# Two-layer trunk with conv-pool mixer, attention, gates and feed-forward blocks

A Trainium2 kernel in Tile, and a series of changes to it. Each change is traced through the code, then its result is given.

The kernel keeps the 512-token residual in four `r` tiles and runs a convolution and pooling mixer, a gate and a feed-forward block, then attention, a gate and a second feed-forward block. Matrix operands are split into a rounded `hi` and a remainder `lo`, and `mm3` adds three products in a PSUM bank. The class `Weights` streams the units listed in `order` through three `wraw` slots and seven `whi`/`wlo` slots; `take` hands them out in that sequence and `free` allows later splits. PSUM is shared by four `psa` and four `psb` tiles, and `pipeline` interleaves the tail of a product, normalisation, transposes and the next product. Data dependencies and slot releases order the engines, and `pin` adds written order in the attention phase.

## The inputs

The reference program's inputs, by name, type and shape:

~~~text
x: float32 [1, 512, 1024]
p: float32 [2, 1, 512, 256]
mix_w_in: float32 [1, 1024, 1536]
pool_w: float32 [1, 4, 128, 128]
pool_scale: float32 [1, 512]
conv_dw_w: float32 [1, 31, 512]
conv_dw_b: float32 [1, 512]
conv_ln_g: float32 [1, 512]
conv_ln_b: float32 [1, 512]
mix_w_out: float32 [1, 1024, 1024]
attn_w_qkv: float32 [1, 1024, 3072]
attn_rel_bias: float32 [1, 16, 513]
attn_w_o: float32 [1, 1024, 1024]
ln_mix_g: float32 [2, 1024]
ln_mix_b: float32 [2, 1024]
ffn_w_up: float32 [2, 1024, 5632]
ffn_dw_w: float32 [2, 3, 2816]
ffn_dw_b: float32 [2, 2816]
ffn_w_down: float32 [2, 2816, 1024]
ple_w_proj: float32 [2, 256, 1024]
ple_w_gate: float32 [2, 1024, 1024]
ple_b_gate: float32 [2, 1024]
ln_ffn_g: float32 [2, 1024]
ln_ffn_b: float32 [2, 1024]
~~~

## The kernel

This version passes the check below.

~~~python
from collections import deque
from itertools import chain
import concourse.bass as bass
import concourse.tile as tile
from concourse import mybir
from concourse.masks import make_identity
from concourse._compat import with_exitstack
F32 = mybir.dt.float32
F32R = mybir.dt.float32r
AF = mybir.ActivationFunctionType
ALU = mybir.AluOpType
PSUM = bass.MemoryType.PSUM
P = 128
S = 512
D = 1024
KD = D // P
NT = S // P
DFF = 2816
KF = DFF // P
HD = 64
NH = 16
NP = NH // 2
TAPS = 31
PAD = TAPS - 1
POOL_WINDOWS = (2, 4, 8, 16)
CHUNKS = (6, 8, 8)
NB = 7
NRAW = 3
TICK = (6, 4)
LAG = 2
WARM = 2
NOSYNC = mybir.DependencyInfo(mybir.DependencyClass.NoSync, mybir.DependencyReason.DATA)
ALPHA = 4.0 ** 0.25
EPS = 1e-5
NEG = -1e30
C_DW = 0
C_DWB = C_DW + 4 * TAPS
C_CG = C_DWB + 4
C_CB = C_CG + 4
C_PS = C_CB + 4
C_FW = C_PS + 4
C_FB = C_FW + 2 * KF * 3
C_RC = C_FB + 2 * KF
C_N = C_RC + 16 * len(POOL_WINDOWS)
@with_exitstack
def trunk(ctx, tc, x, xt, pt, cols, w_in, w_pool, w_mo, w_qk, w_v, w_o, relb, rows, w_up, w_dn, w_pp, w_pg, out):
    nc = tc.nc
    vec, act, pool, pe = nc.vector, nc.scalar, nc.gpsimd, nc.tensor
    const = ctx.enter_context(tc.tile_pool(name="const", bufs=1))
    bcp = ctx.enter_context(tc.tile_pool(name="bcp", bufs=1))
    big = ctx.enter_context(tc.tile_pool(name="big", bufs=1))
    wp = ctx.enter_context(tc.tile_pool(name="wp", bufs=NB))
    sm = ctx.enter_context(tc.tile_pool(name="sm", bufs=2))
    psp = ctx.enter_context(tc.tile_pool(name="psp", bufs=4, space=PSUM))
    def psa():
        return psp.tile([P, 512], F32, tag="a", name="psa")
    def psb():
        return psp.tile([P, 512], F32, tag="b", name="psb")
    def split_into(hi, lo, src, eng=vec):
        act.copy(hi, src)
        eng.tensor_tensor(lo, src, hi.bitcast(F32), op=ALU.subtract)
    def mm3(o, ah, al, bh, bl, first, last):
        pe.matmul(o, lhsT=ah, rhs=bh, start=first, stop=False)
        pe.matmul(o, lhsT=ah, rhs=bl, start=False, stop=False)
        pe.matmul(o, lhsT=al, rhs=bh, start=False, stop=last)
    mark = [0]
    def pin(engines):
        ins = nc.cur_bb.bb.instructions
        for eng in engines:
            prev = None
            for i in ins[mark[0] :]:
                if i.engine == eng.engine:
                    if prev is not None:
                        tc.add_manual_dep(i, prev.name, NOSYNC, reason="written order")
                    prev = i
        mark[0] = len(ins)
    order = [w_in[u] for u in range(8)] + [w_pp[0], w_pp[1], w_pool] + [w_mo[u] for u in range(8)]
    order += [w_pg[u] for u in range(8)]
    def ffn_order(i):
        f0 = 0
        for nk in CHUNKS:
            order.extend(w_up[i][u] for u in range(2 * f0, 2 * (f0 + nk)))
            for h in range(2):
                u0 = h * (KF // 2) + f0 // 2
                order.extend(w_dn[i][u] for u in range(u0, u0 + nk // 2))
            f0 += nk
    ffn_order(0)
    order += [w_v[u] for u in range(8)] + [w_qk[u] for u in range(2 * NP)] + [w_o[u] for u in range(8)]
    for h in range(2):
        order += [w_pg[8 + 4 * h + u] for u in range(4)] + [w_pp[2 + h]]
    ffn_order(1)
    class Weights:
        def __init__(self):
            self.raw, self.parts = [], []
            self.taken = self.freed = 0
            self.lag, self.auto, self.eng = 0, True, vec
        def piece(self, n, cuts):
            ap = order[n]
            if n == len(self.raw):
                self.raw.append((wp.tile([P, 1024], F32, tag="wraw", name="wraw", bufs=NRAW), ap.shape[-1]))
            c = slice((0, *cuts)[-2], min(cuts[-1], ap.shape[-1]))
            nc.sync.dma_start(self.raw[n][0][:, c], ap[:, c])
        def load(self, n):
            while len(self.raw) < min(n, len(order)):
                self.piece(len(self.raw), (1024,))
        def split(self, cuts=None):
            raw, n = self.raw[len(self.parts)]
            hi = wp.tile([P, 1024], F32R, tag="whi", name="whi")
            lo = wp.tile([P, 1024], F32R, tag="wlo", name="wlo")
            self.parts.append((hi, lo))
            c0 = 0
            for c1 in cuts or (n,):
                split_into(hi[:, c0:c1], lo[:, c0:c1], raw[:, c0:c1], self.eng)
                c0 = c1
                if cuts:
                    yield
        def pump(self, most=NB):
            n = min(len(order), self.freed + NB - self.lag, len(self.parts) + most)
            while len(self.parts) < n:
                self.load(len(self.parts) + NRAW)
                for _ in self.split():
                    pass
            self.load(len(self.parts) + NRAW)
        def take(self):
            self.taken += 1
            while len(self.parts) < self.taken:
                self.pump_one()
            return self.parts[self.taken - 1]
        def pump_one(self):
            assert len(self.parts) < self.freed + NB
            self.load(len(self.parts) + NRAW)
            for _ in self.split():
                pass
        def free(self):
            self.freed += 1
            if self.auto:
                self.pump()
    W = Weights()
    def fm_gen(o, a):
        hi, lo = W.take()
        for k in range(KD):
            c = slice(k * P, k * P + P)
            mm3(o, hi[:, c], lo[:, c], a[0][:, k, :], a[1][:, k, :], k == 0, k == KD - 1)
            if k == KD // 2 - 1:
                yield
        W.free()
    def fm_tile(a):
        o = psa()
        for _ in fm_gen(o, a):
            pass
        return o
    def tm_mm(o, t, unit, kk, a, k0, first, last):
        ts = slice(t * P, (t + 1) * P)
        c = slice(kk * 512, (kk + 1) * 512)
        ah, al = a(k0 + kk)
        mm3(o, ah[:, ts], al[:, ts], unit[0][:, c], unit[1][:, c], first, last)
    def of(pair):
        return lambda k: (pair[0][:, k, :], pair[1][:, k, :])
    def tm_units(o, a, ks, nk):
        unit = None
        for k in ks:
            if k % 2 == 0:
                unit = W.take()
            for t in range(NT):
                tm_mm(o[t], t, unit, k % 2, a, k - k % 2, k == 0, k == nk - 1)
            if k % 2:
                W.free()
            yield
    def tm_first(o, a, nk):
        unit = W.take()
        for t in range(NT):
            for k in range(2):
                tm_mm(o[t], t, unit, k, a, 0, k == 0, k == nk - 1)
            if t == NT - 1:
                W.free()
            if t % 2:
                yield
    def run(gen):
        for _ in gen:
            pass
    class ByToken:
        def __init__(self, a, nk, alloc):
            self.a, self.nk, self.alloc = a, nk, alloc
            self.units, self.o, self.done = None, {}, [0] * NT
        def rest(self, t):
            self.mm(t, range(self.done[t], self.nk))
        def mm(self, t, ks=None):
            if self.units is None:
                self.units = [W.take() for _ in range(self.nk // 2)]
            if t not in self.o:
                self.o[t] = self.alloc()
            for k in range(self.nk) if ks is None else ks:
                self.done[t] = k + 1
                tm_mm(self.o[t], t, self.units[k // 2], k % 2, self.a, k - k % 2, k == 0, k == self.nk - 1)
                if t == NT - 1 and k % 2:
                    W.free()
    def pipeline(acc, pre, tr, mm, ev):
        W.eng = pool
        acc(0)
        acc(1)
        pre(0)
        acc(2)
        pre(1)
        tr(0)
        W.auto = False
        acc(3)
        W.pump(2)
        pre(2)
        W.auto = True
        W.pump()
        tr(1)
        mm(0)
        pre(3)
        ev(0)
        tr(2)
        mm(1)
        ev(1)
        tr(3)
        mm(2)
        ev(2)
        W.eng = vec
        mm(3)
        ev(3)
    ident = const.tile([P, P], F32, name="ident")
    cst = const.tile([P, C_N], F32, name="cst")
    eps_t = const.tile([P, 1], F32, name="eps_t")
    nhalf = const.tile([P, 1], F32, name="nhalf")
    def col(i):
        return cst[:, i : i + 1]
    r = [const.tile([P, D], F32, name=f"r{t}") for t in range(NT)]
    A0 = (big.tile([P, 8, 512], F32R, name="a0h"), big.tile([P, 8, 512], F32R, name="a0l"))
    wa = big.tile([P, 4, D], F32, tag="a1h", name="wa")
    A1 = [None, big.tile([P, 8, 512], F32R, name="a1l")]
    def bcast_row(i, tag):
        t = bcp.tile([P, D], F32, tag=tag, name=tag)
        nc.sync.dma_start(t, rows[i : i + 1, :].broadcast_to([P, D]))
        return t
    H = (slice(0, 512), slice(512, 1024))
    class Norm:
        def __init__(self, row):
            self.g, self.b = bcast_row(row, "g"), bcast_row(row + 1, "b")
            self.st = [sm.tile([P, 2, 6], F32, tag="st", name="st", bufs=4) for _ in range(NT)]
        def stats(self, t, h):
            vec.bn_stats(self.st[t][:, h, :], r[t][:, H[h]])
        def moments(self, t):
            mv = sm.tile([P, 2], F32, tag="mv", name="mv")
            vec.bn_aggr(mv, self.st[t])
            ve = sm.tile([P, 1], F32, tag="ve", name="ve")
            vec.tensor_scalar(ve, mv[:, 1:2], EPS, None, op0=ALU.add)
            rs = sm.tile([P, 1], F32, tag="rs", name="rs")
            pool.tensor_tensor(rs, ve, nhalf, op=ALU.pow)
            return mv, rs
        def apply(self, t, mv, rs, h):
            c = H[h]
            vec.scalar_tensor_tensor(r[t][:, c], r[t][:, c], mv[:, 0:1], self.g[:, c], op0=ALU.subtract, op1=ALU.mult)
            vec.scalar_tensor_tensor(r[t][:, c], r[t][:, c], rs[:, 0:1], self.b[:, c], op0=ALU.mult, op1=ALU.add)
        def whole(self, t):
            mv, rs = self.moments(t)
            for h in range(2):
                self.apply(t, mv, rs, h)
    def transposed(t, dst):
        for h in range(2):
            p = psa()
            for f in range(4):
                pe.transpose(p[:, f * P : (f + 1) * P], r[t][:, h * 512 + f * P : h * 512 + (f + 1) * P], ident)
            dh = dst[0][:, 4 * h : 4 * h + 4, t * P : (t + 1) * P]
            dl = dst[1][:, 4 * h : 4 * h + 4, t * P : (t + 1) * P]
            split_into(dh, dl, p.rearrange("p (f c) -> p f c", f=4))
    def residual(t, h, o, scale):
        c = H[h]
        if scale:
            vec.scalar_tensor_tensor(r[t][:, c], r[t][:, c], ALPHA, o, op0=ALU.mult, op1=ALU.add)
        else:
            vec.tensor_tensor(r[t][:, c], r[t][:, c], o, op=ALU.add)
    class Gate:
        def __init__(self, h, bg, mp, tag, pp=None, pth=None):
            self.tag = tag
            self.h, self.bg, self.mp, self.pp, self.pth = h, bg, mp, pp, pth
            self.by = ByToken(of(A0), KD, psa)
            self.q, self.u = {}, None
        def mm(self, t):
            self.by.mm(t)
            if self.pp is None:
                if self.u is None:
                    self.u = W.take()
                self.q[t] = psb()
                for k in range(2):
                    tm_mm(self.q[t], t, self.u, k, of(self.pth), 0, k == 0, k == 1)
                if t == NT - 1:
                    W.free()
        def ev(self, t):
            c = H[self.h]
            s = self.mp.tile([P, 512], F32, tag=self.tag, name="gs", bufs=2)
            vec.tensor_tensor(s, self.by.o[t], self.bg[:, c], op=ALU.add)
            act.activation(s, s, AF.Sigmoid)
            q = self.q[t] if self.pp is None else self.pp[t][:, c]
            vec.tensor_tensor(s, s, q, op=ALU.mult)
            residual(t, self.h, s, True)
    def mix_to_gate(norm, by, gates):
        def pre(t):
            residual(t, 1, by.o[t], True)
            norm.stats(t, 1)
            norm.whole(t)
        pipeline(by.rest, pre, lambda t: transposed(t, A0), gates[0].mm, gates[0].ev)
        for t in range(NT):
            gates[1].mm(t)
            if t:
                gates[1].ev(t - 1)
        gates[1].ev(NT - 1)
    def feed_forward(i, nxt):
        with tc.tile_pool(name=f"ffn{i}", bufs=2, reuse_waits="tile") as fp:
            own = (fp.tile([P, 8, 512], F32R, name="hh", bufs=1), fp.tile([P, 8, 512], F32R, name="hl", bufs=1))
            norm = None
            f0 = 0
            for ci, nk in enumerate(CHUNKS):
                hh, hl = own if ci == 1 else A1
                for f in range(nk):
                    ft = f0 + f
                    pg = fm_tile(A0)
                    t = fp.tile([P, S], F32, tag="t", name="t", bufs=2)
                    wc = C_FW + (i * KF + ft) * 3
                    act.activation(t, pg, AF.Identity, bias=col(C_FB + i * KF + ft), scale=col(wc + 2))
                    vec.scalar_tensor_tensor(t[:, 1:], pg[:, : S - 1], col(wc + 1), t[:, 1:], op0=ALU.mult, op1=ALU.add)
                    vec.scalar_tensor_tensor(t[:, 2:], pg[:, : S - 2], col(wc), t[:, 2:], op0=ALU.mult, op1=ALU.add)
                    act.activation(t, t, AF.Gelu_apprx_tanh)
                    pv = fm_tile(A0)
                    hr = fp.tile([P, S], F32, tag="hr", name="hr", bufs=2)
                    vec.tensor_tensor(hr, t, pv, op=ALU.mult)
                    split_into(hh[:, f, :], hl[:, f, :], hr)
                f0 += nk
                a = of((hh, hl))
                o = [psb() for _ in range(NT)]
                run(tm_units(o, a, range(nk), nk))
                lastc = ci == len(CHUNKS) - 1
                if lastc:
                    norm = Norm(5 * i + 3)
                for t in range(NT):
                    residual(t, 0, o[t], False)
                    if lastc:
                        norm.stats(t, 0)
                if not lastc:
                    o = [psa() for _ in range(NT)]
                    run(tm_units(o, a, range(nk), nk))
                    for t in range(NT):
                        residual(t, 1, o[t], False)
                    continue
                by = ByToken(a, nk, psa)
                def pre(t):
                    residual(t, 1, by.o[t], False)
                    norm.stats(t, 1)
                    norm.whole(t)
                def final(t):
                    residual(t, 1, by.o[t], False)
                    norm.stats(t, 1)
                    mv, rs = norm.moments(t)
                    for h in range(2):
                        norm.apply(t, mv, rs, h)
                        nc.sync.dma_start(out[t * P : (t + 1) * P, H[h]], r[t][:, H[h]])
                if nxt:
                    pipeline(by.mm, pre, lambda t: transposed(t, A0), nxt.mm, nxt.ev)
                else:
                    for t in range(NT):
                        by.mm(t)
                        if t:
                            final(t - 1)
                    final(NT - 1)
    with tc.tile_pool(name="mix", bufs=1, reuse_waits="tile") as mp:
        xr = [mp.tile([P, D], F32, tag="pp", name="xr", bufs=4) for _ in range(4)]
        cuts = (256, 1024)
        W.piece(0, cuts[:1])
        nc.sync.dma_start(xr[0][:, H[0]], xt[0][:, H[0]])
        W.piece(1, cuts[:1])
        nc.sync.dma_start(xr[0][:, H[1]], xt[0][:, H[1]])
        W.piece(0, cuts)
        W.piece(1, cuts)
        for u in range(1, 4):
            nc.sync.dma_start(xr[u], xt[u])
        nc.sync.dma_start(cst, cols)
        W.load(3)
        vec.memset(eps_t, EPS)
        vec.memset(nhalf, -0.5)
        warm = mp.tile([P, S], F32, tag="sg", name="warm", bufs=2)
        vec.memset(warm, 0.0)
        act.activation(warm[:, :1], warm[:, :1], AF.Sigmoid)
        wps = psb()
        for n in range(WARM):
            pe.matmul(wps, lhsT=warm[:, :P], rhs=warm, start=True, stop=True)
        ones = mp.tile([P, P], F32, name="ones")
        pool.memset(ones, 1.0 / 512.0)
        glus = [mp.tile([P, PAD + S], F32, tag="glu", name="glu", bufs=4) for _ in range(4)]
        for g in glus:
            pool.memset(g[:, :PAD], 0.0)
        make_identity(nc, ident)
        bg, convs, hs = deque(), deque(), []
        def tap(on_pool):
            k, np_, nd, c, glu, h, acc = convs[0]
            w = col(C_DW + c * TAPS + k)
            src = glu[:, k : k + S]
            if on_pool:
                if np_ == 0:
                    act.activation(h, src, AF.Copy, scale=w)
                else:
                    pr = mp.tile([P, S], F32, tag="pr", name="pr", bufs=4)
                    act.activation(pr, src, AF.Copy, scale=w)
                    pool.tensor_tensor(h, h, pr, op=ALU.add)
                np_ += 1
            else:
                if nd == 0:
                    vec.tensor_scalar(acc, src, w, col(C_DWB + c), op0=ALU.mult, op1=ALU.add)
                else:
                    vec.scalar_tensor_tensor(acc, src, w, acc, op0=ALU.mult, op1=ALU.add)
                nd += 1
            convs[0] = (k + 1, np_, nd, c, glu, h, acc)
            if k + 1 == TAPS:
                convs.popleft()
                bg.append(lambda: vec.tensor_tensor(h, h, acc, op=ALU.add))
        def tick(n, m):
            for i in range(max(n, m)):
                if i < m and convs:
                    tap(True)
                if i < n:
                    if bg and (i % 2 == 0 or not convs):
                        bg.popleft()()
                    elif convs:
                        tap(False)
        def conv(c, pv, pg):
            sg = mp.tile([P, S], F32, tag="sg", name="sg", bufs=2)
            act.activation(sg, pg, AF.Sigmoid)
            glu = glus[c]
            vec.tensor_tensor(glu[:, PAD:], pv, sg, op=ALU.mult)
            h = mp.tile([P, S], F32, tag="h", name="h", bufs=4)
            hs.append(h)
            convs.append((0, 0, 0, c, glu, h, psb()))
        NW = len(POOL_WINDOWS)
        bands = mp.tile([P, NW, 256], F32R, name="bands")
        corr = [mp.tile([P, NW, 16], F32R, name=f"corr{e}") for e in range(2)]
        def make_bands():
            for g, win in enumerate(POOL_WINDOWS):
                m = mp.tile([P, 256], F32, tag="pm", name="pm", bufs=2)
                pool.memset(m, 1.0 / win)
                pool.affine_select(m, m, pattern=[[1, 256]], compare_op=ALU.is_ge, fill=0.0, base=0, channel_multiplier=-1)
                pool.affine_select(
                    m, m, pattern=[[-1, 256]], compare_op=ALU.is_ge, fill=0.0, base=win - 1, channel_multiplier=1
                )
                cm = mp.tile([P, 16], F32, tag="pc", name="pc", bufs=2)
                rc = cst[:, C_RC + 16 * g : C_RC + 16 * g + 16]
                vec.scalar_tensor_tensor(cm, rc, 1.0 / win, m[:, :16], op0=ALU.subtract, op1=ALU.mult)
                vec.tensor_scalar(cm, cm, float(win), None, op0=ALU.mult)
                split_into(corr[0][:, g, :], corr[1][:, g, :], cm)
                pool.affine_select(
                    m, m, pattern=[[1, 256]], compare_op=ALU.not_equal, fill=1.0 / win - 1.0, base=0, channel_multiplier=-1
                )
                act.copy(bands[:, g, :], m)
        am = (A1[1][:, 0:4, :], A1[1][:, 4:8, :])
        def group(t):
            ts = slice(t * P, (t + 1) * P)
            o = psa()
            ov = o.rearrange("p (u c) -> p u c", u=4)
            for k in range(KD):
                lhs = xr[k // 2][:, H[k % 2]][:, ts]
                pe.matmul(ov, lhsT=lhs, rhs=wa[:, :, k * P : (k + 1) * P], start=k == 0, stop=k == KD - 1)
            split_into(am[0][:, t, :], am[1][:, t, :], o)
        def window(g):
            o = psa()
            gs = slice(g * P, (g + 1) * P)
            for e in range(2):
                for t in (0, 2, 1, 3):
                    n = min(256, S - t * P)
                    lhs = am[e][:, t, gs]
                    pe.matmul(
                        o[:, t * P : t * P + n], lhsT=lhs, rhs=bands[:, g, :n], start=e == 0 and t == 0, stop=False
                    )
            for n, (e, c) in enumerate(((0, 0), (0, 1), (1, 0))):
                pe.matmul(o[:, :16], lhsT=am[e][:, 0, gs], rhs=corr[c][:, g, :], start=False, stop=n == 2)
            split_into(A1[0][:, g, :], A1[0][:, 4 + g, :], o)
        s0, s1 = W.split(cuts), W.split(cuts)
        o = [psa(), psa()]
        def x_split(k):
            c = H[k % 2]
            split_into(A0[0][:, k, :], A0[1][:, k, :], xr[k // 2][:, c])
        next(s0)
        x_split(0)
        next(s1)
        x_split(1)
        us = [W.take(), W.take()]
        for k in range(KD):
            c = slice(k * P, k * P + P)
            for i in range(2):
                mm3(o[i], us[i][0][:, c], us[i][1][:, c], A0[0][:, k, :], A0[1][:, k, :], k == 0, k == KD - 1)
            if k == 0:
                next(s0)
                next(s1)
            if k + 2 < KD:
                x_split(k + 2)
        W.lag, W.auto = LAG, False
        W.free()
        W.free()
        conv(0, *o)
        tick(4, 3)
        W.pump()
        for c in range(1, 4):
            pv = fm_tile(A0)
            tick(*TICK)
            W.pump()
            pg = fm_tile(A0)
            tick(*TICK)
            W.pump()
            conv(c, pv, pg)
            nc.sync.dma_start(wa[:, c, :], w_in[8 + c])
            if c == 1:
                nc.sync.dma_start(wa[:, 0, :], w_in[8])
        make_bands()
        for t in range(NT):
            nc.sync.dma_start(r[t], x[t * P : (t + 1) * P, :])
        for t in range(NT):
            group(t)
            tick(*TICK)
            W.pump()
        norm = Norm(0)
        pth = [mp.tile([P, 2, S], F32R, name=f"pth{e}") for e in range(2)]
        for k in range(2):
            raw = mp.tile([P, S], F32, tag="pr", name="ptr", bufs=4)
            nc.sync.dma_start(raw, pt[0][:, H[k]])
            split_into(pth[0][:, k, :], pth[1][:, k, :], raw)
        pp = [mp.tile([P, D], F32, tag="pp", name="pp", bufs=4) for _ in range(NT)]
        for h in range(2):
            u = W.take()
            for t in range(NT):
                o = psa()
                for k in range(2):
                    tm_mm(o, t, u, k, of(pth), 0, k == 0, k == 1)
                act.copy(pp[t][:, H[h]], o)
            W.free()
            tick(*TICK)
            W.pump()
            if h == 0:
                A1[0] = big.tile([P, 8, 512], F32R, tag="a1h", name="a1h")
                for g in range(NW):
                    window(g)
        W.auto = True
        while bg or convs:
            tick(2, 1)
        y = A1[:]
        wpl = W.take()
        for g in range(4):
            o = psa()
            gs = slice(g * P, (g + 1) * P)
            mm3(o, wpl[0][:, gs], wpl[1][:, gs], A1[0][:, g, :], A1[0][:, 4 + g, :], True, True)
            yh = y[0][:, g, :]
            act.activation(yh, o, AF.Copy, scale=col(C_PS + g))
            vec.scalar_tensor_tensor(y[1][:, g, :], o, col(C_PS + g), yh.bitcast(F32), op0=ALU.mult, op1=ALU.subtract)
        W.free()
        o = [psb() for _ in range(NT)]
        first = tm_units(o, of(y), range(KD), KD)
        pm = psa()
        for c in range(4):
            pe.matmul(pm, lhsT=ones, rhs=hs[c], start=c == 0, stop=c == 3)
        sqs = []
        for c in range(4):
            vec.tensor_tensor(hs[c], hs[c], pm, op=ALU.subtract)
            sq = mp.tile([P, S], F32, tag="pr", name="sq", bufs=4)
            act.activation(sq, hs[c], AF.Square)
            sqs.append(sq)
        next(first)
        next(first)
        pvr = psa()
        for t in range(NT):
            for c in range(4):
                pe.matmul(pvr[:, t : t + 1], lhsT=sqs[c][:, t * P : (t + 1) * P], rhs=ones[:, 0:1], start=c == 0, stop=c == 3)
        ve = sm.tile([P, NT], F32, tag="nm", name="ve4")
        vec.tensor_scalar(ve, pvr[:, :NT], EPS, None, op0=ALU.add)
        rs = sm.tile([P, NT], F32, tag="rc", name="rs4")
        pool.tensor_tensor(rs, ve, nhalf.broadcast_to([P, NT]), op=ALU.pow)
        next(first)
        dg = mp.tile([P, S], F32, tag="sg", name="dg", bufs=2)
        for t in range(NT):
            vec.tensor_scalar(dg[:, t * P : (t + 1) * P], ident, rs[:, t : t + 1], 512.0, op0=ALU.mult, op1=ALU.mult)
        rstd = psa()
        pe.matmul(rstd, lhsT=ones, rhs=dg, start=True, stop=True)
        next(first)
        for c in range(4):
            vec.tensor_tensor(hs[c], hs[c], rstd, op=ALU.mult)
            yb = mp.tile([P, S], F32, tag="pr", name="yb", bufs=4)
            act.activation(yb, hs[c], AF.Silu, bias=col(C_CB + c), scale=col(C_CG + c))
            split_into(y[0][:, 4 + c, :], y[1][:, 4 + c, :], yb)
        W.lag = 0
        run(first)
        for t in range(NT):
            residual(t, 0, o[t], True)
            norm.stats(t, 0)
        bgate = bcast_row(2, "bg")
        mix_to_gate(norm, ByToken(of(y), KD, psa), [Gate(h, bgate, mp, "sg", pp=pp) for h in range(2)])
    vv = [a.rearrange("p k c -> p (k c)").rearrange("p (t q e d) -> p t q e d", t=NT, q=4, e=4) for a in A1]
    def v_split(h, t, o):
        src = o.rearrange("p (q e d) -> p q e d", q=4, e=2)
        split_into(vv[h][:, t, :, 0:4:3, :], vv[h][:, t, :, 1:3, :], src)
    class V:
        by = ByToken(of(A0), KD, psa)
        mm = by.mm
        def ev(t):
            v_split(0, t, V.by.o[t])
    feed_forward(0, V)
    pin(())
    with tc.tile_pool(name="attn", bufs=1, reuse_waits="tile") as mp:
        o = [psb() for _ in range(NT)]
        run(tm_units(o, of(A0), range(KD), KD))
        for t in range(NT):
            v_split(1, t, o[t])
        qh, ql = ([mp.tile([P, S], F32R, name=f"q{n}{e}") for e in range(2)] for n in "hl")
        own = (slice(0, 64), slice(64, P))
        oth = own[::-1]
        for e in range(2):
            vec.memset(ql[e][oth[e], :].bitcast(F32), 0.0)
        ph, pl = (mp.tile([P, 1408], F32R, name=f"p{n}") for n in "hl")
        for a in (ph, pl):
            vec.memset(a[:, 896:1024].bitcast(F32), 0.0)
        at0 = mp.tile([P, 2, 4, S], F32R, name="at0")
        at1 = A1[0].rearrange("p (a k) c -> p a k c", a=2)
        def at(k):
            a = at0 if k < 4 else at1
            return a[:, 0, k % 4, :], a[:, 1, k % 4, :]
        kks = {}
        def project():
            for p in range(NP):
                o = psa()
                yield from fm_gen(o, A0)
                yield
                kk = kks[p] = [mp.tile([P, S], F32R, tag=f"kk{e}", name="kk", bufs=2) for e in range(2)]
                for e in range(2):
                    act.copy(kk[e][own[e], :], o[own[e], :])
                for e in range(2):
                    vec.tensor_tensor(kk[e][oth[e], :], o[own[e], :], kk[e][own[e], :].bitcast(F32), op=ALU.subtract)
                yield
                yield
                o = psa()
                yield from fm_gen(o, A0)
                yield
                for e in range(2):
                    act.activation(qh[e][own[e], :], o[own[e], :], AF.Copy, scale=0.125)
                act.activation(qh[0][oth[0], :], o[own[0], :], AF.Copy, scale=0.125)
                for e in range(2):
                    vec.scalar_tensor_tensor(ql[e][own[e], :], o[own[e], :], 0.125, qh[e][own[e], :].bitcast(F32), op0=ALU.mult, op1=ALU.subtract)
                yield
                act.activation(qh[1][oth[1], :], o[own[1], :], AF.Copy, scale=0.125)
                yield
        bts, ss = {}, {}
        SO = (0, 128, 384, 768)
        def load_bias(i):
            bt = bts[i] = mp.tile([P, S], F32, tag="bt", name="bt", bufs=2)
            nc.sync.dma_start(bt, relb[i])
            pool.memset(bt[:64, S - 64 :], NEG)
        def scores(i):
            p, e = divmod(i, 2)
            kk, bt = kks[p][e], bts[i]
            mx = sm.tile([P, NT], F32, tag="mx", name="mx")
            s = mp.tile([P, 1280], F32, tag="s", name="s", bufs=2)
            for bs in ((3,), (2,), (1, 0)):
                bank = psb()
                for b in bs:
                    o, nn = bank[:, 256 * (1 - b) :] if b < 2 else bank, max(P * (b + 1), 256)
                    qs = slice(P * b, P * b + P)
                    pe.matmul(o[:, :nn], lhsT=qh[e][:, qs], rhs=kk[:, :nn], start=True, stop=False)
                    pe.matmul(o[:, :nn], lhsT=ql[e][:, qs], rhs=kk[:, :nn], start=False, stop=True)
                for b in bs:
                    o, n = bank[:, 256 * (1 - b) :] if b < 2 else bank, P * (b + 1)
                    vec.tensor_tensor_reduce(s[:, SO[b] : SO[b] + n], o[:, :n], bt[:, S - n :], 1.0, -3.0e38, op0=ALU.add, op1=ALU.max, accum_out=mx[:, b : b + 1])
            nm = sm.tile([P, NT], F32, tag="nm", name="nm")
            vec.tensor_scalar(nm, mx, -1.0, None, op0=ALU.mult)
            ss[i] = (s, nm)
        def exps(i):
            s, nm = ss[i]
            sums = sm.tile([P, NT], F32, tag="sums", name="sums")
            for b in (3, 2, 1, 0):
                c = slice(SO[b], SO[b] + P * (b + 1))
                act.activation(s[:, c], s[:, c], AF.Exp, bias=nm[:, b : b + 1], accum_out=sums[:, b : b + 1])
            rc = sm.tile([P, NT], F32, tag="rc", name="rc")
            vec.reciprocal(rc, sums)
            for b in (3, 2, 1, 0):
                n = P * (b + 1)
                c = slice(SO[b], SO[b] + n)
                pool.tensor_tensor(s[:, c], s[:, c], rc[:, b : b + 1].broadcast_to([P, n]), op=ALU.mult)
        PO = (0, 512, 1152, 1024)
        def probs(i):
            s, _ = ss.pop(i)
            for js in ((0,), (1,), (3, 2)):
                bank = psb()
                n = 0
                for j in js:
                    for b in range(j, NT):
                        pe.transpose(bank[:, n : n + P], s[:, SO[b] + j * P : SO[b] + (j + 1) * P], ident)
                        n += P
                so = PO[js[0]]
                split_into(ph[:, so : so + n], pl[:, so : so + n], bank[:, :n])
        oos = {}
        def values(i):
            p, e = divmod(i, 2)
            if e == 0:
                oos[p] = mp.tile([P, S], F32, tag="oo", name="oo", bufs=1)
            oo = oos[p]
            o = psb()
            q, w = divmod(p, 4)
            for j in range(NT):
                lhs = vv[q][:, j, w, 2 * e : 2 * e + 2, :].rearrange("p a d -> p (a d)")
                q0, sl = min(j, 2) * P, slice(PO[j] - (P if j == 3 else 0), PO[j] + (NT - j) * P)
                pe.matmul(o[:, q0:], lhsT=lhs, rhs=ph[:, sl], start=j == 0, stop=False)
                pe.matmul(o[:, q0:], lhsT=lhs, rhs=pl[:, sl], start=False, stop=j == NT - 1)
            act.copy(oo[own[e], :], o[oth[e], :])
            vec.tensor_tensor(oo[own[e], :], o[own[e], :], oo[own[e], :], op=ALU.add)
            if e == 1:
                split_into(*at(p), oo)
        load_bias(0)
        proj = project()
        for _ in range(9):
            next(proj)
        wo0 = None
        wo = None
        norm = None
        def fill():
            nonlocal wo, wo0
            if wo is None:
                if next(proj, 0) != 0:
                    return
                wo0 = [psa() for _ in range(NT)]
                wo = chain(tm_first(wo0, at, KD), tm_units(wo0, at, range(2, KD), KD))
            next(wo)
        for i in range(NH + 1):
            if i + 1 < NH:
                load_bias(i + 1)
            if i < NH:
                scores(i)
            fill()
            if i:
                probs(i - 1)
            if wo is None:
                next(proj)
            if i < NH:
                exps(i)
            if wo is None:
                next(proj)
            fill()
            if i:
                values(i - 1)
            if i == 8:
                norm = Norm(5)
                bgate = bcast_row(7, "bg")
        by = ByToken(at, KD, psb)
        by.mm(0, range(KD - 1))
        run(wo)
        for t in range(NT):
            residual(t, 0, wo0[t], True)
            norm.stats(t, 0)
        pth = [ph[:, :D].rearrange("p (k t) -> p k t", k=2), pl[:, :D].rearrange("p (k t) -> p k t", k=2)]
        raw = mp.tile([P, D], F32, tag="s", name="ptr", bufs=2)
        nc.sync.dma_start(raw, pt[1])
        split_into(*pth, raw.rearrange("p (k t) -> p k t", k=2))
        mix_to_gate(norm, by, [Gate(h, bgate, mp, "bt", pth=pth) for h in range(2)])
        pin((pe, act, vec, pool))
    feed_forward(1, None)
def _fm(w, np):
    g = w.shape[1] // P
    return w.reshape(KD, P, g, P).transpose(2, 1, 0, 3).reshape(g, P, D)
def _tm(w, np):
    k, h = w.shape[0] // 256, w.shape[1] // 512
    w = w.reshape(k, 2, P, h, 512).transpose(3, 0, 2, 1, 4)
    return w.reshape(h * k, P, 1024)
def _pairs(a, b, np):
    k = a.shape[0]
    return np.stack([a.reshape(k, -1, P), b.reshape(k, -1, P)], axis=2).reshape(k, -1)
def kernel(**inputs):
    import numpy as np
    import concourse.bacc as bacc
    from concourse.bass_utils import run_bass_kernel_spmd
    v = {k: np.asarray(a) for k, a in inputs.items()}
    f = np.ascontiguousarray
    x = v["x"][0]
    w_in = v["mix_w_in"][0]
    win = np.concatenate([_pairs(w_in[:, 512:1024], w_in[:, 1024:], np), w_in[:, :512]], axis=1)
    qkv = v["attn_w_qkv"][0]
    rel = v["attn_rel_bias"][0]
    idx = np.minimum(384 + np.arange(P)[:, None] - np.arange(S)[None, :], 256) + 256
    def cols(a):
        n, c = a.shape
        return a.reshape(n, c // P, P).transpose(2, 1, 0).reshape(P, -1)
    pos = np.minimum(np.arange(1, 17, dtype=np.float32)[None, :], np.array(POOL_WINDOWS, np.float32)[:, None])
    rc = np.broadcast_to((np.float32(1) / pos).reshape(1, -1), (P, 64))
    cst = np.concatenate(
        [cols(v["conv_dw_w"][0])]
        + [cols(v[n]) for n in ("conv_dw_b", "conv_ln_g", "conv_ln_b", "pool_scale")]
        + [cols(v["ffn_dw_w"][i]) for i in range(2)]
        + [cols(v["ffn_dw_b"][i : i + 1]) for i in range(2)]
        + [rc.astype(np.float32)],
        axis=1,
    )
    rows = np.stack([v[n][i] for i in range(2) for n in ("ln_mix_g", "ln_mix_b", "ple_b_gate", "ln_ffn_g", "ln_ffn_b")])
    arrays = {
        "x": f(x),
        "xt": f(x.T.reshape(4, 2, P, S).transpose(0, 2, 1, 3).reshape(4, P, 1024)),
        "pt": f(v["p"][:, 0].transpose(0, 2, 1).reshape(2, 2, P, S).transpose(0, 2, 1, 3).reshape(2, P, 1024)),
        "cols": f(cst),
        "w_in": f(_fm(win, np)),
        "w_pool": f(v["pool_w"][0].transpose(1, 0, 2).reshape(P, 512)),
        "w_mo": f(_tm(v["mix_w_out"][0], np)),
        "w_qk": f(_fm(_pairs(qkv[:, D : 2 * D], qkv[:, :D], np), np)),
        "w_v": f(_tm(qkv[:, 2 * D :], np)),
        "w_o": f(_tm(v["attn_w_o"][0], np)),
        "relb": f(rel[:, idx]),
        "rows": f(rows),
        "w_up": f(np.stack([_fm(_pairs(w[:, :DFF], w[:, DFF:], np), np) for w in v["ffn_w_up"]])),
        "w_dn": f(np.stack([_tm(w, np) for w in v["ffn_w_down"]])),
        "w_pp": f(np.concatenate([_tm(w, np) for w in v["ple_w_proj"]])),
        "w_pg": f(np.concatenate([_tm(w, np) for w in v["ple_w_gate"]])),
    }
    nc = bacc.Bacc("TRN2", target_bir_lowering=False, num_devices=1, dynamic_dma_scratch_size=1024)
    arrays = {f"in_{k}": a for k, a in arrays.items()}
    args = [nc.dram_tensor(k, a.shape, mybir.dt.from_np(a.dtype), kind="ExternalInput").ap() for k, a in arrays.items()]
    args.append(nc.dram_tensor("out_0", (S, D), F32, kind="ExternalOutput").ap())
    with tile.TileContext(nc, schedule_with_timeline_sim=True) as tc:
        trunk(tc, *args)
    res = run_bass_kernel_spmd(nc, [arrays], core_ids=[0])
    return res.results[0]["out_0"].reshape(1, S, D)
~~~

## The check

Each version is built for the chip and then run in the instruction-level simulator with its race detector on. The run must end, and the outputs must be finite and agree with the reference within bounds. A version can fail by a data race (a PSUM bank conflict among them), a semaphore race, a deadlock, NaN or inf, wrong values, a read of memory that it has not written, or a refusal by the build. The simulator fills memory that was never written with NaN and refuses most reads of bytes that still belong to an earlier tile. Tile gives a tile its slot at its first write; tiles of one tag take their slots in the order in which the code first writes them, while other ready work may be reordered; a deadlock over slots is found when the kernel is built.

## Change 1, to the kernel above

~~~diff
--- before.py
+++ after.py
@@ -56,9 +56,9 @@
         return psp.tile([P, 512], F32, tag="a", name="psa")
     def psb():
         return psp.tile([P, 512], F32, tag="b", name="psb")
-    def split_into(hi, lo, src, eng=vec):
+    def split_into(hi, lo, src):
         act.copy(hi, src)
-        eng.tensor_tensor(lo, src, hi.bitcast(F32), op=ALU.subtract)
+        vec.tensor_tensor(lo, src, hi.bitcast(F32), op=ALU.subtract)
     def mm3(o, ah, al, bh, bl, first, last):
         pe.matmul(o, lhsT=ah, rhs=bh, start=first, stop=False)
         pe.matmul(o, lhsT=ah, rhs=bl, start=False, stop=False)
@@ -110,7 +110,7 @@
             self.parts.append((hi, lo))
             c0 = 0
             for c1 in cuts or (n,):
-                split_into(hi[:, c0:c1], lo[:, c0:c1], raw[:, c0:c1], self.eng)
+                split_into(hi[:, c0:c1], lo[:, c0:c1], raw[:, c0:c1])
                 c0 = c1
                 if cuts:
                     yield
@@ -195,7 +195,6 @@
                 if t == NT - 1 and k % 2:
                     W.free()
     def pipeline(acc, pre, tr, mm, ev):
-        W.eng = pool
         acc(0)
         acc(1)
         pre(0)
~~~

The `eng` argument of `split_into` is removed, so every `lo` subtraction runs on `vec`, and `pipeline` no longer sets `W.eng = pool`. Two things are to be checked: whether every remaining call of `split_into` matches the three-argument signature, and whether each `wlo` write that `vec` now makes inside `pipeline` waits only for matmuls that need no later `vec` work.

`split_into` is called from `split`, `transposed`, `feed_forward`, `make_bands`, `group`, `window`, `x_split`, both `pth` loads, the `yb` loop, `v_split`, `probs` and `values`. `split_into(*at(p), oo)` and `split_into(*pth, ...)` unpack two views and add a source. Only the call in `split` had a fourth argument, and it is edited, so every call fits. The remaining `W.eng = vec` sets an attribute that no line reads.

The Trainium skill's PSUM page calls the vector queue strict FIFO, so a blocked subtraction holds later `vec` work. `wlo` has seven slots; unit m overwrites unit m − 7, which `self.freed + NB - self.lag` requires to be freed. In the mix pipeline `acc(3)` frees units 15 to 18, and the two pumps then split 22 to 25. The matmuls of `acc(3)` use the bank of `by.o[1]`, last read in `pre(1)`, and `tr(0)` needs `r[0]` from `pre(0)`. Both are written before `W.pump(2)`. The other two pipelines also free their four units in `acc(3)`, ahead of the pumps. No `wlo` write waits for later `vec` work.

Verdict: it passes the check.

Result: the version passed the check.

## Change 2, to the kernel above

~~~diff
--- before.py
+++ after.py
@@ -93,7 +93,7 @@
         def __init__(self):
             self.raw, self.parts = [], []
             self.taken = self.freed = 0
-            self.lag, self.auto, self.eng = 0, True, vec
+            self.lag, self.auto = 0, True
         def piece(self, n, cuts):
             ap = order[n]
             if n == len(self.raw):
@@ -110,7 +110,7 @@
             self.parts.append((hi, lo))
             c0 = 0
             for c1 in cuts or (n,):
-                split_into(hi[:, c0:c1], lo[:, c0:c1], raw[:, c0:c1], self.eng)
+                split_into(hi[:, c0:c1], lo[:, c0:c1], raw[:, c0:c1])
                 c0 = c1
                 if cuts:
                     yield
@@ -195,7 +195,6 @@
                 if t == NT - 1 and k % 2:
                     W.free()
     def pipeline(acc, pre, tr, mm, ev):
-        W.eng = pool
         acc(0)
         acc(1)
         pre(0)
@@ -218,7 +217,6 @@
         tr(3)
         mm(2)
         ev(2)
-        W.eng = vec
         mm(3)
         ev(3)
     ident = const.tile([P, P], F32, name="ident")
@@ -250,14 +248,18 @@
             rs = sm.tile([P, 1], F32, tag="rs", name="rs")
             pool.tensor_tensor(rs, ve, nhalf, op=ALU.pow)
             return mv, rs
-        def apply(self, t, mv, rs, h):
+        def center(self, t, mv, h):
             c = H[h]
             vec.scalar_tensor_tensor(r[t][:, c], r[t][:, c], mv[:, 0:1], self.g[:, c], op0=ALU.subtract, op1=ALU.mult)
+        def scale(self, t, rs, h):
+            c = H[h]
             vec.scalar_tensor_tensor(r[t][:, c], r[t][:, c], rs[:, 0:1], self.b[:, c], op0=ALU.mult, op1=ALU.add)
         def whole(self, t):
             mv, rs = self.moments(t)
             for h in range(2):
-                self.apply(t, mv, rs, h)
+                self.center(t, mv, h)
+            for h in range(2):
+                self.scale(t, rs, h)
     def transposed(t, dst):
         for h in range(2):
             p = psa()
@@ -354,7 +356,9 @@
                     norm.stats(t, 1)
                     mv, rs = norm.moments(t)
                     for h in range(2):
-                        norm.apply(t, mv, rs, h)
+                        norm.center(t, mv, h)
+                    for h in range(2):
+                        norm.scale(t, rs, h)
                         nc.sync.dma_start(out[t * P : (t + 1) * P, H[h]], r[t][:, H[h]])
                 if nxt:
                     pipeline(by.mm, pre, lambda t: transposed(t, A0), nxt.mm, nxt.ev)
~~~

`W.eng` is removed, so weight splits use the default engine of `split_into`, and `Norm.apply` becomes `center` and `scale`, each run over both halves in turn. Two things are to be checked: whether each half of `r[t]` is centered, then scaled, before its output DMA or any other reader, and whether no use of `W.eng` or `norm.apply` remains.

In `whole`, `vec` centers half 0, centers half 1, then scales half 0 and half 1. Each half still gets `(r - mean) * g` followed by `* rs + b`, on columns that the other half does not touch. The next reader, `transposed(t, A0)`, is written after `pre(t)`. In `final`, both `center` calls come first, and each `nc.sync.dma_start(out[...], r[t][:, H[h]])` follows the `scale` of its own half. `mv` and `rs` have two slots each, and their last readers for token block t are written before `moments(t + 2)`. Every reader sees a centered and scaled half.

`W.eng` stood at four lines: the constructor, the call in `split`, and two assignments in `pipeline`. All four are edited, and `split_into` keeps `eng=vec`. `norm.apply` had two callers, `whole` and `final`, both rewritten, so no name is left undefined. Weight splits now always subtract on `vec`; `pump` splits unit m only once unit m − 7 is freed, so the matmuls they wait for, their inputs and the reads that release their banks are written earlier.

Verdict: it passes the check.

Result: the version passed the check.

## Change 3, on top of change 2

~~~diff
--- before.py
+++ after.py
@@ -56,9 +56,9 @@
         return psp.tile([P, 512], F32, tag="a", name="psa")
     def psb():
         return psp.tile([P, 512], F32, tag="b", name="psb")
-    def split_into(hi, lo, src, eng=vec):
+    def split_into(hi, lo, src):
         act.copy(hi, src)
-        eng.tensor_tensor(lo, src, hi.bitcast(F32), op=ALU.subtract)
+        vec.tensor_tensor(lo, src, hi.bitcast(F32), op=ALU.subtract)
     def mm3(o, ah, al, bh, bl, first, last):
         pe.matmul(o, lhsT=ah, rhs=bh, start=first, stop=False)
         pe.matmul(o, lhsT=ah, rhs=bl, start=False, stop=False)
@@ -510,40 +510,39 @@
             tick(*TICK)
             W.pump()
             conv(c, pv, pg)
-            nc.sync.dma_start(wa[:, c, :], w_in[8 + c])
-            if c == 1:
-                nc.sync.dma_start(wa[:, 0, :], w_in[8])
+            if c > 1:
+                for u in range(2 * c - 4, 2 * c - 2):
+                    nc.sync.dma_start(wa[:, u, :], w_in[8 + u])
         make_bands()
-        for t in range(NT):
-            nc.sync.dma_start(r[t], x[t * P : (t + 1) * P, :])
+        ptr = [mp.tile([P, S], F32, tag="sg", name="ptr", bufs=2) for _ in range(2)]
+        for k in range(2):
+            nc.sync.dma_start(ptr[k], pt[0][:, H[k]])
         for t in range(NT):
             group(t)
-            tick(*TICK)
+            tick(4, 4)
             W.pump()
+            nc.sync.dma_start(r[t], x[t * P : (t + 1) * P, :])
         norm = Norm(0)
         pth = [mp.tile([P, 2, S], F32R, name=f"pth{e}") for e in range(2)]
         for k in range(2):
-            raw = mp.tile([P, S], F32, tag="pr", name="ptr", bufs=4)
-            nc.sync.dma_start(raw, pt[0][:, H[k]])
-            split_into(pth[0][:, k, :], pth[1][:, k, :], raw)
+            split_into(pth[0][:, k, :], pth[1][:, k, :], ptr[k])
         pp = [mp.tile([P, D], F32, tag="pp", name="pp", bufs=4) for _ in range(NT)]
-        for h in range(2):
-            u = W.take()
-            for t in range(NT):
-                o = psa()
-                for k in range(2):
-                    tm_mm(o, t, u, k, of(pth), 0, k == 0, k == 1)
-                act.copy(pp[t][:, H[h]], o)
-            W.free()
-            tick(*TICK)
-            W.pump()
-            if h == 0:
-                A1[0] = big.tile([P, 8, 512], F32R, tag="a1h", name="a1h")
-                for g in range(NW):
-                    window(g)
-        W.auto = True
-        while bg or convs:
-            tick(2, 1)
+        def embed(h, u, t):
+            o = psa()
+            for k in range(2):
+                tm_mm(o, t, u, k, of(pth), 0, k == 0, k == 1)
+            act.copy(pp[t][:, H[h]], o)
+        u = W.take()
+        for t in range(NT):
+            embed(0, u, t)
+        W.free()
+        tick(4, 4)
+        W.pump()
+        A1[0] = big.tile([P, 8, 512], F32R, tag="a1h", name="a1h")
+        for g in range(NW):
+            window(g)
+        tick(4, 4)
+        W.pump()
         y = A1[:]
         wpl = W.take()
         for g in range(4):
@@ -554,19 +553,34 @@
             act.activation(yh, o, AF.Copy, scale=col(C_PS + g))
             vec.scalar_tensor_tensor(y[1][:, g, :], o, col(C_PS + g), yh.bitcast(F32), op0=ALU.mult, op1=ALU.subtract)
         W.free()
+        tick(4, 3)
+        W.pump()
         o = [psb() for _ in range(NT)]
-        first = tm_units(o, of(y), range(KD), KD)
+        mo = [W.take() for _ in range(2)]
+        def pooled(t):
+            for k in range(4):
+                tm_mm(o[t], t, mo[k // 2], k % 2, of(y), k - k % 2, k == 0, False)
+        for t in range(3):
+            pooled(t)
+            tick(3, 2)
+        while bg or convs:
+            tick(2, 1)
         pm = psa()
         for c in range(4):
             pe.matmul(pm, lhsT=ones, rhs=hs[c], start=c == 0, stop=c == 3)
+        pooled(3)
+        W.auto = True
+        W.free()
+        W.free()
+        u = W.take()
         sqs = []
         for c in range(4):
             vec.tensor_tensor(hs[c], hs[c], pm, op=ALU.subtract)
             sq = mp.tile([P, S], F32, tag="pr", name="sq", bufs=4)
             act.activation(sq, hs[c], AF.Square)
             sqs.append(sq)
-        next(first)
-        next(first)
+        for t in range(2):
+            embed(1, u, t)
         pvr = psa()
         for t in range(NT):
             for c in range(4):
@@ -575,20 +589,22 @@
         vec.tensor_scalar(ve, pvr[:, :NT], EPS, None, op0=ALU.add)
         rs = sm.tile([P, NT], F32, tag="rc", name="rs4")
         pool.tensor_tensor(rs, ve, nhalf.broadcast_to([P, NT]), op=ALU.pow)
-        next(first)
+        embed(1, u, 2)
         dg = mp.tile([P, S], F32, tag="sg", name="dg", bufs=2)
         for t in range(NT):
             vec.tensor_scalar(dg[:, t * P : (t + 1) * P], ident, rs[:, t : t + 1], 512.0, op0=ALU.mult, op1=ALU.mult)
         rstd = psa()
         pe.matmul(rstd, lhsT=ones, rhs=dg, start=True, stop=True)
-        next(first)
+        embed(1, u, 3)
+        W.free()
         for c in range(4):
             vec.tensor_tensor(hs[c], hs[c], rstd, op=ALU.mult)
             yb = mp.tile([P, S], F32, tag="pr", name="yb", bufs=4)
             act.activation(yb, hs[c], AF.Silu, bias=col(C_CB + c), scale=col(C_CG + c))
             split_into(y[0][:, 4 + c, :], y[1][:, 4 + c, :], yb)
         W.lag = 0
-        run(first)
+        pin((nc.sync,))
+        run(tm_units(o, of(y), range(4, KD), KD))
         for t in range(NT):
             residual(t, 0, o[t], True)
             norm.stats(t, 0)
~~~

The mix phase is rearranged: the second half of the embedding product moves behind the first `w_mo` products, conv ticks are spread between them, DMAs move, and `nc.sync` is pinned. Two things are to be checked: whether each `W.take()` receives the unit of `order` that its matmuls expect, and whether each `pooled(t)` finds a `psb` slot whose conv accumulator has had its last read.

Eight `w_in` units are taken before `u = W.take()`, which receives index 8 of `order`, `w_pp[0]`. The `order` line is unchanged: index 9 is `w_pp[1]`, 10 is `w_pool`, 11 is `w_mo[0]`. So `wpl` receives `w_pp[1]`, and `mo` receives `w_pool` and `w_mo[0]`. `w_pool` has 512 columns, and `split` writes only columns 0:512 of its `hi`. In `pooled(0)` at k = 1, `tm_mm` sets `c` to 512:1024, and the first matmul of `mm3` reads those columns of `unit[0]`. With seven `whi` slots, they still belong to unit 10 − 7 = 3, and the read is refused.

The wrong matrix in `wpl` is used earlier, but its columns are written, so it spoils only values, which are compared at the end.

The `psb` tiles are `wps`, four accumulators, then `o`, so `o[t]` takes accumulator t's bank. Ticks issue 7 + 60 + 32 + 16 + 7 = 122 operations before `pooled(0)`, covering convolutions 0 to 2 with their final adds. Convolution 3's final add follows `pooled(1)`. That place holds.

Verdict: it reads memory that it has not written, or goes out of bounds.

Result: the version read memory that it had not written, or went out of bounds.

~~~text
RuntimeError: Attempt to read data for sbuf tensor whi_452 (id: 85) accessed memory that's potentially conflicting with
  - whi_235 (line 108, id: 47)
~~~

## Change 4, on top of change 2

~~~diff
--- before.py
+++ after.py
@@ -56,9 +56,9 @@
         return psp.tile([P, 512], F32, tag="a", name="psa")
     def psb():
         return psp.tile([P, 512], F32, tag="b", name="psb")
-    def split_into(hi, lo, src, eng=vec):
+    def split_into(hi, lo, src):
         act.copy(hi, src)
-        eng.tensor_tensor(lo, src, hi.bitcast(F32), op=ALU.subtract)
+        vec.tensor_tensor(lo, src, hi.bitcast(F32), op=ALU.subtract)
     def mm3(o, ah, al, bh, bl, first, last):
         pe.matmul(o, lhsT=ah, rhs=bh, start=first, stop=False)
         pe.matmul(o, lhsT=ah, rhs=bl, start=False, stop=False)
@@ -74,7 +74,7 @@
                         tc.add_manual_dep(i, prev.name, NOSYNC, reason="written order")
                     prev = i
         mark[0] = len(ins)
-    order = [w_in[u] for u in range(8)] + [w_pp[0], w_pp[1], w_pool] + [w_mo[u] for u in range(8)]
+    order = [w_in[u] for u in range(8)] + [w_pp[0], w_pool, w_mo[0], w_mo[1], w_pp[1]] + [w_mo[u] for u in range(2, 8)]
     order += [w_pg[u] for u in range(8)]
     def ffn_order(i):
         f0 = 0
@@ -510,40 +510,39 @@
             tick(*TICK)
             W.pump()
             conv(c, pv, pg)
-            nc.sync.dma_start(wa[:, c, :], w_in[8 + c])
-            if c == 1:
-                nc.sync.dma_start(wa[:, 0, :], w_in[8])
+            if c > 1:
+                for u in range(2 * c - 4, 2 * c - 2):
+                    nc.sync.dma_start(wa[:, u, :], w_in[8 + u])
         make_bands()
-        for t in range(NT):
-            nc.sync.dma_start(r[t], x[t * P : (t + 1) * P, :])
+        ptr = [mp.tile([P, S], F32, tag="sg", name="ptr", bufs=2) for _ in range(2)]
+        for k in range(2):
+            nc.sync.dma_start(ptr[k], pt[0][:, H[k]])
         for t in range(NT):
             group(t)
-            tick(*TICK)
+            tick(4, 4)
             W.pump()
+            nc.sync.dma_start(r[t], x[t * P : (t + 1) * P, :])
         norm = Norm(0)
         pth = [mp.tile([P, 2, S], F32R, name=f"pth{e}") for e in range(2)]
         for k in range(2):
-            raw = mp.tile([P, S], F32, tag="pr", name="ptr", bufs=4)
-            nc.sync.dma_start(raw, pt[0][:, H[k]])
-            split_into(pth[0][:, k, :], pth[1][:, k, :], raw)
+            split_into(pth[0][:, k, :], pth[1][:, k, :], ptr[k])
         pp = [mp.tile([P, D], F32, tag="pp", name="pp", bufs=4) for _ in range(NT)]
-        for h in range(2):
-            u = W.take()
-            for t in range(NT):
-                o = psa()
-                for k in range(2):
-                    tm_mm(o, t, u, k, of(pth), 0, k == 0, k == 1)
-                act.copy(pp[t][:, H[h]], o)
-            W.free()
-            tick(*TICK)
-            W.pump()
-            if h == 0:
-                A1[0] = big.tile([P, 8, 512], F32R, tag="a1h", name="a1h")
-                for g in range(NW):
-                    window(g)
-        W.auto = True
-        while bg or convs:
-            tick(2, 1)
+        def embed(h, u, t):
+            o = psa()
+            for k in range(2):
+                tm_mm(o, t, u, k, of(pth), 0, k == 0, k == 1)
+            act.copy(pp[t][:, H[h]], o)
+        u = W.take()
+        for t in range(NT):
+            embed(0, u, t)
+        W.free()
+        tick(4, 4)
+        W.pump()
+        A1[0] = big.tile([P, 8, 512], F32R, tag="a1h", name="a1h")
+        for g in range(NW):
+            window(g)
+        tick(4, 4)
+        W.pump()
         y = A1[:]
         wpl = W.take()
         for g in range(4):
@@ -554,19 +553,34 @@
             act.activation(yh, o, AF.Copy, scale=col(C_PS + g))
             vec.scalar_tensor_tensor(y[1][:, g, :], o, col(C_PS + g), yh.bitcast(F32), op0=ALU.mult, op1=ALU.subtract)
         W.free()
+        tick(4, 3)
+        W.pump()
         o = [psb() for _ in range(NT)]
-        first = tm_units(o, of(y), range(KD), KD)
+        mo = [W.take() for _ in range(2)]
+        def pooled(t):
+            for k in range(4):
+                tm_mm(o[t], t, mo[k // 2], k % 2, of(y), k - k % 2, k == 0, False)
+        for t in range(3):
+            pooled(t)
+            tick(3, 2)
+        while bg or convs:
+            tick(2, 1)
         pm = psa()
         for c in range(4):
             pe.matmul(pm, lhsT=ones, rhs=hs[c], start=c == 0, stop=c == 3)
+        pooled(3)
+        W.auto = True
+        W.free()
+        W.free()
+        u = W.take()
         sqs = []
         for c in range(4):
             vec.tensor_tensor(hs[c], hs[c], pm, op=ALU.subtract)
             sq = mp.tile([P, S], F32, tag="pr", name="sq", bufs=4)
             act.activation(sq, hs[c], AF.Square)
             sqs.append(sq)
-        next(first)
-        next(first)
+        for t in range(2):
+            embed(1, u, t)
         pvr = psa()
         for t in range(NT):
             for c in range(4):
@@ -575,20 +589,22 @@
         vec.tensor_scalar(ve, pvr[:, :NT], EPS, None, op0=ALU.add)
         rs = sm.tile([P, NT], F32, tag="rc", name="rs4")
         pool.tensor_tensor(rs, ve, nhalf.broadcast_to([P, NT]), op=ALU.pow)
-        next(first)
+        embed(1, u, 2)
         dg = mp.tile([P, S], F32, tag="sg", name="dg", bufs=2)
         for t in range(NT):
             vec.tensor_scalar(dg[:, t * P : (t + 1) * P], ident, rs[:, t : t + 1], 512.0, op0=ALU.mult, op1=ALU.mult)
         rstd = psa()
         pe.matmul(rstd, lhsT=ones, rhs=dg, start=True, stop=True)
-        next(first)
+        embed(1, u, 3)
+        W.free()
         for c in range(4):
             vec.tensor_tensor(hs[c], hs[c], rstd, op=ALU.mult)
             yb = mp.tile([P, S], F32, tag="pr", name="yb", bufs=4)
             act.activation(yb, hs[c], AF.Silu, bias=col(C_CB + c), scale=col(C_CG + c))
             split_into(y[0][:, 4 + c, :], y[1][:, 4 + c, :], yb)
         W.lag = 0
-        run(first)
+        pin((nc.sync,))
+        run(tm_units(o, of(y), range(4, KD), KD))
         for t in range(NT):
             residual(t, 0, o[t], True)
             norm.stats(t, 0)
~~~

The mix phase is rearranged, with `embed(1, ...)` behind the first `w_mo` products and ticks between them, `nc.sync` pinned, and `order` rewritten. Two things are to be checked: whether each `pooled(t)` finds a `psb` slot whose conv accumulator has had its last read, and whether the sequence of `W.take()` calls matches the new `order` unit for unit.

The `psb` tiles are `wps`, four convolution accumulators, then `o`, so with four banks `o[t]` takes accumulator t's bank. Each convolution needs 31 taps and one final add that reads its accumulator, 128 operations in all. Before `pooled(0)` the ticks issue 7 + 60 + 32 + 16 + 7 = 122: convolutions 0 to 2 with their final adds, and 26 taps of convolution 3. The tick after `pooled(0)` issues its last five taps, the next one its final add, ahead of `pooled(3)`. Each bank has had its last read. The Trainium skill's PSUM page says a starting matmul clears the written bits of a whole bank; each `o[t]` fills one and starts only at k = 0, so the later k = 4 to 7 accumulate.

After eight `w_in` units the takes are `u`, `wpl`, two for `mo`, `u` again, two in `tm_units(o, of(y), range(4, KD), KD)`, then four in `ByToken`. `order` lists `w_pp[0]`, `w_pool`, `w_mo[0]`, `w_mo[1]`, `w_pp[1]`, `w_mo[2]` to `w_mo[7]`. They agree unit for unit, and the frees keep that sequence.

Verdict: it passes the check.

Result: the version passed the check.

## Change 5, on top of change 4

~~~diff
--- before.py
+++ after.py
@@ -56,9 +56,9 @@
         return psp.tile([P, 512], F32, tag="a", name="psa")
     def psb():
         return psp.tile([P, 512], F32, tag="b", name="psb")
-    def split_into(hi, lo, src):
+    def split_into(hi, lo, src, eng=vec):
         act.copy(hi, src)
-        vec.tensor_tensor(lo, src, hi.bitcast(F32), op=ALU.subtract)
+        eng.tensor_tensor(lo, src, hi.bitcast(F32), op=ALU.subtract)
     def mm3(o, ah, al, bh, bl, first, last):
         pe.matmul(o, lhsT=ah, rhs=bh, start=first, stop=False)
         pe.matmul(o, lhsT=ah, rhs=bl, start=False, stop=False)
@@ -217,6 +217,7 @@
         tr(3)
         mm(2)
         ev(2)
+        W.eng = vec
         mm(3)
         ev(3)
     ident = const.tile([P, P], F32, name="ident")
@@ -248,18 +249,14 @@
             rs = sm.tile([P, 1], F32, tag="rs", name="rs")
             pool.tensor_tensor(rs, ve, nhalf, op=ALU.pow)
             return mv, rs
-        def center(self, t, mv, h):
+        def apply(self, t, mv, rs, h):
             c = H[h]
             vec.scalar_tensor_tensor(r[t][:, c], r[t][:, c], mv[:, 0:1], self.g[:, c], op0=ALU.subtract, op1=ALU.mult)
-        def scale(self, t, rs, h):
-            c = H[h]
             vec.scalar_tensor_tensor(r[t][:, c], r[t][:, c], rs[:, 0:1], self.b[:, c], op0=ALU.mult, op1=ALU.add)
         def whole(self, t):
             mv, rs = self.moments(t)
             for h in range(2):
-                self.center(t, mv, h)
-            for h in range(2):
-                self.scale(t, rs, h)
+                self.apply(t, mv, rs, h)
     def transposed(t, dst):
         for h in range(2):
             p = psa()
@@ -356,9 +353,7 @@
                     norm.stats(t, 1)
                     mv, rs = norm.moments(t)
                     for h in range(2):
-                        norm.center(t, mv, h)
-                    for h in range(2):
-                        norm.scale(t, rs, h)
+                        norm.apply(t, mv, rs, h)
                         nc.sync.dma_start(out[t * P : (t + 1) * P, H[h]], r[t][:, H[h]])
                 if nxt:
                     pipeline(by.mm, pre, lambda t: transposed(t, A0), nxt.mm, nxt.ev)
@@ -553,26 +548,11 @@
             act.activation(yh, o, AF.Copy, scale=col(C_PS + g))
             vec.scalar_tensor_tensor(y[1][:, g, :], o, col(C_PS + g), yh.bitcast(F32), op0=ALU.mult, op1=ALU.subtract)
         W.free()
-        tick(4, 3)
-        W.pump()
         o = [psb() for _ in range(NT)]
-        mo = [W.take() for _ in range(2)]
-        def pooled(t):
-            for k in range(4):
-                tm_mm(o[t], t, mo[k // 2], k % 2, of(y), k - k % 2, k == 0, False)
-        for t in range(3):
-            pooled(t)
-            tick(3, 2)
-        while bg or convs:
-            tick(2, 1)
+        first = tm_units(o, of(y), range(KD), KD)
         pm = psa()
         for c in range(4):
             pe.matmul(pm, lhsT=ones, rhs=hs[c], start=c == 0, stop=c == 3)
-        pooled(3)
-        W.auto = True
-        W.free()
-        W.free()
-        u = W.take()
         sqs = []
         for c in range(4):
             vec.tensor_tensor(hs[c], hs[c], pm, op=ALU.subtract)
@@ -595,16 +575,14 @@
             vec.tensor_scalar(dg[:, t * P : (t + 1) * P], ident, rs[:, t : t + 1], 512.0, op0=ALU.mult, op1=ALU.mult)
         rstd = psa()
         pe.matmul(rstd, lhsT=ones, rhs=dg, start=True, stop=True)
-        embed(1, u, 3)
-        W.free()
+        next(first)
         for c in range(4):
             vec.tensor_tensor(hs[c], hs[c], rstd, op=ALU.mult)
             yb = mp.tile([P, S], F32, tag="pr", name="yb", bufs=4)
             act.activation(yb, hs[c], AF.Silu, bias=col(C_CB + c), scale=col(C_CG + c))
             split_into(y[0][:, 4 + c, :], y[1][:, 4 + c, :], yb)
         W.lag = 0
-        pin((nc.sync,))
-        run(tm_units(o, of(y), range(4, KD), KD))
+        run(first)
         for t in range(NT):
             residual(t, 0, o[t], True)
             norm.stats(t, 0)
~~~

The `eng` argument and `Norm.apply` return, and in the mix phase the `pooled` products, some ticks, the drain loop, a `W.take()`, `embed(1, u, 3)` and a pin give way to `first`. Two things are to be checked: whether `convs` and `bg` are empty before the `pm` matmuls read `hs`, and whether the `embed(1, ...)` calls read a held `w_pp[1]` and fill every `pp[t]`.

Four convolutions need 4 × 31 taps and 4 final adds, 128 operations. The ticks left before `pm` issue 7 + 60 + 32 + 8 + 8 = 115, which finishes convolutions 0 to 2 (96) and gives convolution 3 only 19 taps. `convs` is not empty, and `hs[3]` lacks 12 taps and its accumulator. Its first pool tap has written it, so the `pm` matmuls read wrong numbers but no unwritten bytes.

With the second `u = W.take()` gone, `u` is still `w_pp[0]`, already freed. Its tiles keep their slots until their last read, so `embed(1, ...)` reads written but wrong weights. `first` likewise takes `w_pp[1]` as its third unit. These faults show only in the final comparison.

`embed(1, u, t)` runs for t = 0, 1 and 2. Columns 512:1024 of `pp[3]` are never written. Tag "pp" has four slots, so `pp[3]` lies where `xr[3]` lay. `gates[1].ev(3)` reads `self.pp[t][:, c]` with `c = H[1]`, bytes still belonging to `xr[3]`, and the read is refused.

Verdict: it reads memory that it has not written, or goes out of bounds.

Result: the version read memory that it had not written, or went out of bounds.

~~~text
RuntimeError: Attempt to read data for sbuf tensor pp_751 (id: 141) accessed memory that's potentially conflicting with
  - xr_91 (line 367, id: 21)
~~~
